# A change to a kernel

A Trainium2 kernel in raw Bass for eight cores. Each change is traced through the code before it is run; then its result is given, and at the end why.

## The inputs

From the reference program:

~~~python
D_MODEL = 1024
BATCH = 8
SEQ = 2048
DEPTH = 1
DEC_BATCH = 128
DEC_SEQ = 4
PAST_LEN = 16384
PAGE_SIZE = 128
N_META = 16
MIX_W = D_MODEL
POOL_W = MIX_W // 2
CONV_W = MIX_W - POOL_W
POOL_WINDOWS = (2, 4, 8, 16)
N_POOL_GROUPS = len(POOL_WINDOWS)
POOL_GC = POOL_W // N_POOL_GROUPS
POOL_BUF = max(POOL_WINDOWS) - 1
CONV_K = 3
D_FF = 2816
EPS = 1e-6
kernel_name = "hybrid_pool_shortconv_convffn_step"
def setup_inputs(seed: int = 0) -> dict:
    key = jax.random.key(seed)
    ks = jax.random.split(key, 20)
    n = jax.random.normal
    f32 = jnp.float32
    return {
        "x_prompt": n(ks[0], (BATCH, SEQ, D_MODEL), f32),
        "x_sample": n(ks[1], (DEC_BATCH, DEC_SEQ, D_MODEL), f32),
        "state_pool": n(ks[2], (DEPTH, DEC_BATCH, POOL_BUF, POOL_W), f32),
        "state_conv": n(ks[3], (DEPTH, DEC_BATCH, CONV_K - 1, CONV_W), f32),
        "state_ffn": n(ks[4], (DEPTH, DEC_BATCH, CONV_K - 1, 2 * D_FF), f32),
        "meta_tokens": n(ks[5], (N_META, D_MODEL), f32),
        "norm_mix": 1.0 + 0.05 * n(ks[6], (DEPTH, D_MODEL), f32),
        "w_in": n(ks[7], (DEPTH, D_MODEL, POOL_W + 3 * CONV_W), f32) * D_MODEL ** -0.5,
        "w_pool": n(ks[8], (DEPTH, N_POOL_GROUPS, POOL_GC, POOL_GC), f32) * POOL_GC ** -0.5,
        "pool_scale": 1.0 + 0.1 * n(ks[9], (DEPTH, POOL_W), f32),
        "conv_w": n(ks[10], (DEPTH, CONV_K, CONV_W), f32) * CONV_K ** -0.5,
        "w_out": n(ks[11], (DEPTH, MIX_W, D_MODEL), f32) * MIX_W ** -0.5,
        "norm_ffn": 1.0 + 0.05 * n(ks[12], (DEPTH, D_MODEL), f32),
        "w_up": n(ks[13], (DEPTH, D_MODEL, 2 * D_FF), f32) * D_MODEL ** -0.5,
        "ffn_conv_w": n(ks[14], (DEPTH, CONV_K, 2 * D_FF), f32) * CONV_K ** -0.5,
        "ffn_conv_b": 0.02 * n(ks[15], (DEPTH, 2 * D_FF), f32),
        "w_down": n(ks[16], (DEPTH, D_FF, D_MODEL), f32) * D_FF ** -0.5,
        "norm_final": 1.0 + 0.05 * n(ks[17], (D_MODEL,), f32),
    }
~~~

## The kernel

This version passes the check below. Parts that the changes do not touch are left out, as marked.

~~~python
from contextlib import ExitStack
import numpy as np
import concourse.bass as bass
import concourse.mybir as mybir
from concourse.bass_utils import run_bass_kernel_spmd
F32 = mybir.dt.float32
BF16 = mybir.dt.bfloat16
AF = mybir.ActivationFunctionType
ALU = mybir.AluOpType
D = 1024
NCORES = 8
SEQ = 2048
NMETA = 16
NSEQ = 16
# ... lines 15 to 19 left out
DFF = 2816
# ... lines 21 to 23 left out
TW = 512
WINDOWS = (2, 4, 8, 16)
# ... lines 26 to 31 left out
C_G1, C_G2, C_PS, C_CW, C_FW, C_FB, NCST = 0, 8, 16, 20, 32, 164, 208
ENGS = ("pe", "act", "dve", "pool", "sp")
SAME_ENG_DIST = 1 << 30
class Op:
    __slots__ = ("eng", "fn", "deps", "dsem", "idx", "pos", "sig", "signal")
    def __init__(self, eng, fn, deps, dsem, idx):
# ... lines 38 to 40 left out
        self.dsem = dsem
# ... lines 42 to 45 left out
class Prog:
# ... lines 47 to 50 left out
    def op(self, eng, fn, reads=(), writes=(), dsem=None):
        deps = set()
        for k in reads:
            w = self.last_writer.get(k)
            if w is not None:
                deps.add(w)
        for k in writes:
            w = self.last_writer.get(k)
            if w is not None:
                deps.add(w)
            deps.update(self.readers.get(k, ()))
        idx = len(self.ops)
        self.ops.append(Op(eng, fn, deps, dsem, idx))
        for k in reads:
            self.readers.setdefault(k, []).append(idx)
        for k in writes:
            self.last_writer[k] = idx
            self.readers[k] = []
        return idx
    def emit(self, nc, final_wait_ops=()):
# ... lines 71 to 75 left out
        for o in ops:
            for d in o.deps:
                p = ops[d]
                if p.dsem is not None:
# ... lines 80 to 88 left out
        for o in ops:
            if o.dsem is not None:
                if o.dsem not in cnt:
                    dsems.append(o.dsem)
                cnt[o.dsem] = cnt.get(o.dsem, 0) + 16
                o.sig = (o.dsem, cnt[o.dsem])
# ... lines 95 to 98 left out
        with ExitStack() as es:
# ... lines 100 to 103 left out
            def run_stream(ename, eng):
                waited = {}
                for o in streams[ename]:
                    need = {}
                    for d in o.deps:
# ... lines 109 to 111 left out
                        if p.dsem is None and p.eng == o.eng and (o.eng == "pe" or o.pos - p.pos > SAME_ENG_DIST):
# ... lines 113 to 116 left out
                    for s, v in need.items():
                        if waited.get(s, 0) < v:
# ... lines 119 to 121 left out
                    if o.sig is not None:
                        ins.then_inc(sems[o.sig[0]], 16 if o.dsem is not None else 1)
                if ename == "sp":
                    for d in final_wait_ops:
                        s, v = ops[d].sig
                        if waited.get(s, 0) < v:
# ... lines 128 to 144 left out
def build_nc():
# ... lines 146 to 156 left out
    cst = din("cst", [128, NCST])
    gfin = din("gfin", [128, D])
    st_pool = din("st_pool", [128, 4 * NSEQ * 15])
    st_conv = din("st_conv", [128, 4 * NSEQ * 2])
# ... lines 161 to 169 left out
    P = Prog()
    finals = []
    with ExitStack() as es:
# ... lines 173 to 178 left out
        w_down_sb = sb("w_down_sb", [128, NFF, D], BF16)
# ... lines 180 to 187 left out
        xrot = [sb(f"xrot{i}", [128, D]) for i in range(2)]
        hbuf = [sb(f"hbuf{i}", [128, D], BF16) for i in range(3)]
        hT = sb("hT", [128, 8, TW], BF16)
        aT = sb("aT", [128, 8, TW], BF16)
# ... lines 192 to 195 left out
        def sm(shape, keys, dt=F32):
# ... lines 197 to 222 left out
        stc_sb = sb("stc_sb", [128, 4, NSEQ, 2])[:]
# ... lines 224 to 239 left out
        Usave = sb("Usave", [128, 4, 15])
# ... lines 241 to 255 left out
        CV = [carve(514) for _ in range(2)]
        TT = [carve(512) for _ in range(2)]
# ... lines 258 to 270 left out
        T1SET = dict(U=U2, AB=AB2, GC=GC2, TT=TT2, tag="2", wd=[("wdown", q) for q in range(7, 11)])
# ... lines 272 to 275 left out
        def aT_of(s):
            if s == 1:
                return hT, lambda k, i: ("hT", i)
            return aT, lambda k, i: ("aT", k, i)
        EsV = Esave[:].rearrange("p (h c) t -> p h c t", h=2)
        G = [psum(f"G{i}", [128, TW]) for i in range(6)]
        TR = [psum(f"TR{i}", [128, 8, 128], BF16) for i in range(2)]
        TRF = [TR[i][:].rearrange("p a b -> p (a b)").bitcast(F32) for i in range(2)]
        NG = len(G)
# ... lines 285 to 287 left out
        gfree = list(range(NG))
        gref = {}
        def galloc(nref=1):
            assert gfree, "out of PSUM banks (program-order allocation)"
# ... lines 292 to 294 left out
        def gdone(i):
            gref[i] -= 1
            assert gref[i] >= 0
            if gref[i] == 0:
                gfree.append(i)
        def gk(g):
            return ("G", g)
        def gt(g):
            return ("Gt", g)
        def sub(g, k):
            return G[g][:, k * NSM:(k + 1) * NSM]
        S1T = ["arS1_dve", "arS1_pe", "arS1_pool"]
        S3T = ["arS3_act", "arS3_pool"]
        def cc(col):
            return cst_sb[:, col:col + 1]
# ... lines 310 to 314 left out
        x1 = [x1b[:, i, :] for i in range(4)] + [sm_arena[:, 0:D]]
# ... lines 316 to 318 left out
        def load_x1(s, i):
            r = xr_of(s, i)
            r0 = (s * 4 + i) * 128
            extra = []
            if r == NX - 1 and x1_first[0]:
                x1_first[0] = False
                extra = alias_keys_x
            P.op("sp", lambda e: e.dma_start(out=x1[r], in_=xp[r0:r0 + 128, :]),
                 writes=[("x1", r)] + extra, dsem=f"D_x1_{r}")
        load_x1(0, 0)
        P.op("sp", lambda e: e.dma_start(out=cst_sb[:], in_=cst[:, :]), writes=["cst"], dsem="D_cst")
# ... lines 330 to 335 stand in the diff
            return xt1[i - 2], [("wdown", 3 + i)]
# ... lines 337 to 348 stand in the diff
            P.op("sp", lambda e: e.dma_start(out=stf_sb.rearrange("p a b c -> p (a b c)"), in_=st_ffn[:, :]),
                 reads=[("aT", 5, 0)], writes=[("stf", c) for c in range(44)], dsem="D_stf")
        def load_gfin():
            P.op("sp", lambda e: e.dma_start(out=gfin_sb[:], in_=gfin[:, :]), writes=["gfin", ("smscr", 1), ("Um", 2), ("UsN", 2), ("UsH", 2)], dsem="D_gfin")
        def mk_consts(e):
            for g, w in enumerate(WINDOWS):
                e.memset(invcnt[:, g, w - 1:16], 1.0 / w)
                for t in range(w - 1):
                    e.memset(invcnt[:, g, t:t + 1], 1.0 / (t + 1))
# ... lines 358 to 371 left out
        wplan = list(range(NSLOT)) + list(range(8, NSLOT))
        for _ in range(NST - 2):
            wplan += list(range(NSLOT))
        resident = []
        def res_dma(dst, src, key, name):
            resident.append((dst, src, key, name))
        for q in range(4):
            res_dma(w_out_sb[:, 2 * q:2 * q + 2, :].rearrange("p a b -> p (a b)"),
                    w_out[:, q * 2 * D:(q + 1) * 2 * D], [("wo", 2 * q), ("wo", 2 * q + 1)], f"D_wout{q}")
# ... lines 381 to 395 stand in the diff
        alias_done = set()
        def pump(upto=None):
            while plan:
                kind, i = plan[-1]
                if upto is not None and kind == "w" and i >= upto:
                    return
                if kind == "r":
                    plan.pop()
                    dst, src, key, name = resident[i]
                    P.op("pool", lambda e, dst=dst, src=src: e.dma_start(out=dst, in_=src), writes=key, dsem=name)
                    continue
                if not free_slots:
                    return
                plan.pop()
                slot = free_slots.pop(0)
                slot_of[i] = slot
                extra = []
                if NW <= slot < TMP0 and slot not in alias_done:
                    alias_done.add(slot)
                    extra = alias_keys[slot]
# ... lines 416 to 431 stand in the diff
        def norm_stats(src, nrows, junk, junkkey, srckeys, power=False):
            n = nctr[0]
            nctr[0] += 1
            P.op("act", lambda e: e.activation(out=junk, in_=src, func=AF.Square, accum_out=ss_all[0:nrows, n:n + 1]),
                 reads=srckeys, writes=[("ss", n), junkkey])
            if power:
                P.op("pool", lambda e: e.tensor_scalar(out=rs_all[0:nrows, n:n + 1], in0=ss_all[0:nrows, n:n + 1],
                                                       scalar1=1.0 / D, scalar2=EPS, op0=ALU.mult, op1=ALU.add),
# ... lines 440 to 444 left out
            P.op("act", lambda e: e.activation(out=rs_all[0:nrows, n:n + 1], in_=ss_all[0:nrows, n:n + 1], func=AF.Sqrt,
                                               scale=1.0 / D, bias=epst[0:nrows, :]),
# ... lines 447 to 451 left out
        class Steps:
            def __init__(self, *fns):
                self.fns = list(fns)
            def step(self):
                self.fns.pop(0)()
# ... lines 457 to 459 left out
        def norm_transpose(src, nrows, srckeys, hb, hk, dstT, col0, gcol, dstkeys, power=False, act_scale=False):
            hbv = hb[0:nrows, :]
            n = norm_stats(src, nrows, hbv, hk, srckeys, power)
            def scale():
                if act_scale:
                    if not power:
                        norm_recip(n, nrows)
                    P.op("act", lambda e: e.activation(out=hbv, in_=src, func=AF.Copy, scale=rs_all[0:nrows, n:n + 1]),
                         reads=list(srckeys) + [("rs", n)], writes=[hk])
                    return
                if power:
                    P.op("dve", lambda e: e.tensor_scalar(out=hbv, in0=src, scalar1=rs_all[0:nrows, n:n + 1],
                                                          scalar2=None, op0=ALU.mult),
                         reads=list(srckeys) + [("rs", n)], writes=[hk])
                    return
                norm_recip(n, nrows)
                P.op("dve", lambda e: e.tensor_scalar(out=hbv, in0=src, scalar1=rs_all[0:nrows, n:n + 1], scalar2=None,
                                                      op0=ALU.mult),
                     reads=list(srckeys) + [("rs", n)], writes=[hk])
            def turn():
# ... lines 480 to 488 left out
                P.op("dve", lambda e: e.tensor_tensor(
                    out=dstT[:, :, col0:col0 + nrows], in0=tr[:, :, 0:nrows],
                    in1=cst_sb[:, gcol:gcol + 8].unsqueeze(2).to_broadcast([128, 8, nrows]), op=ALU.mult),
                    reads=[trk, "cst"], writes=dstkeys)
                if hk in HKI:
                    hfree.append(HKI[hk])
            return Steps(scale, turn)
# ... lines 496 to 504 left out
        def load_xrot(s, i):
            b = 4 * s + i
            P.op("sp", lambda e: e.dma_start(out=xrot[b % 2][:], in_=xp[b * 128:b * 128 + 128, :]),
                 writes=[("xrot", b % 2)], dsem=f"D_xrot{b % 2}")
        def norm1_block(s, i, power=False, act_scale=False):
            if s == 0:
                src, sk = x1[i], [("x1", i)]
            elif s == 1:
                src, sk = t1_src(i)
            else:
                b = 4 * s + i
                src, sk = xrot[b % 2][:], [("xrot", b % 2)]
            hb, hk = next_hb()
            dst, keys = hT_of(s)
            return norm_transpose(src, 128, sk, hb, hk, dst, i * 128, C_G1, keys(i), power, act_scale)
        def mm_feat(slot, half, rhsT, rhs_keys, ncols, out_ap, g, nk=8, c0=0):
            def f(e):
                for k in range(nk):
                    ins = e.matmul(out_ap, lhsT=wslot[slot][:, k, half * 128:(half + 1) * 128],
                                   rhs=rhsT[:, k, c0:c0 + ncols], start=(k == 0), stop=(k == nk - 1))
                return ins
            P.op("pe", f, reads=[("W", slot)] + rhs_keys, writes=[g] if isinstance(g, tuple) else [gk(g), gt(g)])
# ... lines 527 to 533 stand in the diff
            def __init__(self, s):
                self.s = s
                self.small = (s == 0)
                self.bs = T1SET if s == 1 else T0SET
                self.src, keys = hT_of(s)
                self.keys = keys
                self.hkeys = [k for i in range(4) for k in keys(i)]
                self.slots = {}
                self.hold = []
                self.banks = {}
                self.pi = 0
            def cols(self, pi, slot, c0, c1):
# ... lines 546 to 548 left out
                ks = [k for i in range(c0 // 128, c1 // 128) for k in self.keys(i)]
                for half in range(2):
                    mm_feat(slot, half, self.src, ks, c1 - c0, G[gg[half]][:, c0:c1], gg[half], c0=c0)
            def smalls(self, slot):
                i = trctr[0] % 2
                trctr[0] += 1
                for half in range(2):
                    mm_feat(slot, half, hTs, ["hTs"], NSM, TRF[i][:, half * NSM:(half + 1) * NSM], ("TR", i))
                return i
            def pair(self, slot, free):
                s, small, bs, pi = self.s, self.small, self.bs, self.pi
                self.pi += 1
                pair = S1_PAIRS[pi]
                if pi not in self.banks:
                    self.cols(pi, slot, 0, TW)
                gg = self.banks[pi]
                gsm = self.smalls(slot) if small else None
                for half, (kind, j) in enumerate(pair):
                    self.slots[(kind, j)] = (gg[half], gsm, half)
                if free:
                    release(slot)
                if bs["tag"]:
                    self.flush(pi)
                for half, (kind, j) in sorted(enumerate(pair), key=lambda t: POST_RANK[t[1][0], "v" in (pair[0][0], pair[1][0])]):
                    g = self.slots[(kind, j)][0]
                    if kind == "u":
                        main_u_out(j, g, bs)
                        rest = small_u(j, gsm, half) if small else None
                        fin_u = main_u(s, j, g, bs)
                        at = U_AT[min(s, 2)][j]
# ... lines 579 to 583 left out
                    elif kind == "gc":
                        gc_out(g, gsm if small else None, half, bs)
                    elif kind == "v":
                        rest = small_cv(j, gsm, half) if small else None
                        main_cv(s, j, g, bs)
                        if rest is not None:
                            rest()
                    elif kind == "gb":
                        bj = j % 2
                        dst, dk = aT_of(s)
                        P.op("dve", lambda e, g=g, j=j, bj=bj, dst=dst: e.tensor_tensor(
                            out=dst[:, 4 + j, :], in0=G[g][:, :], in1=bs["TT"][bj], op=ALU.mult),
                            reads=[gk(g), ("TT" + bs["tag"], bj)] + bs["wd"],
# ... lines 597 to 602 left out
                if not bs["tag"]:
# ... lines 604 to 611 left out
        def subT(i, half):
            return TRF[i][:, half * NSM:(half + 1) * NSM]
        def small_u(j, gsm, half):
            W = WINDOWS[j]
# ... lines 616 to 618 left out
            sp_ap = subT(gsm, half)
            P.op("act", lambda e: e.activation(out=um[:, 15:31], in_=sp_ap[:, 0:16], func=AF.Copy),
                 reads=[("TR", gsm), "zeros"], writes=[("Um", b), ("TRt", gsm)])
            P.op("act", lambda e: e.activation(out=us[:, :, 15:19], in_=v3(sp_ap[:, SOFF:NSM]), func=AF.Copy),
                 reads=[("TR", gsm)], writes=[("UsN", b), ("TRt", gsm)])
            P.op("act", lambda e: e.activation(out=Usave[:, j, :], in_=um[:, 16:31], func=AF.Copy),
                 reads=[("Um", b)], writes=[("Usave", j)])
            def rest():
# ... lines 627 to 633 left out
                while m < W:
                    lo = 15 - (W - 2 * m)
                    dst_m, dst_s = Am[sc][si % 2], As[sc][si % 2]
                    def f(e, cur_m=cur_m, cur_s=cur_s, dst_m=dst_m, dst_s=dst_s, m=m, lo=lo):
                        e.tensor_tensor(out=dst_m[:, lo:31], in0=cur_m[:, lo:31], in1=cur_m[:, lo - m:31 - m], op=ALU.add)
                        return e.tensor_tensor(out=dst_s[:, :, lo:19], in0=cur_s[:, :, lo:19],
                                               in1=cur_s[:, :, lo - m:19 - m], op=ALU.add)
# ... lines 641 to 644 left out
                P.op("pool", lambda e, cur_m=cur_m: e.tensor_tensor(out=cur_m[:, 15:31], in0=cur_m[:, 15:31],
                                                                  in1=invcnt[:, j, :], op=ALU.mult),
                     reads=[("smscr", sc), "invcnt"], writes=[("smscr", sc)])
                def comb(e, cur_m=cur_m, cur_s=cur_s):
                    e.tensor_tensor(out=aTs[:, j, 0:16], in0=cur_m[:, 15:31], in1=um[:, 15:31], op=ALU.subtract)
                    return e.scalar_tensor_tensor(out=v3(aTs[:, j, SOFF:NSM]), in0=cur_s[:, :, 15:19], scalar=1.0 / W,
                                                  in1=us[:, :, 15:19], op0=ALU.mult, op1=ALU.subtract)
# ... lines 652 to 656 left out
        def main_u_out(j, g, bs):
            b = j % 2
            u, tag = bs["U"][b], bs["tag"]
            P.op("act", lambda e: e.activation(out=u[:, 15:527], in_=G[g][:, :], func=AF.Copy),
                 reads=[gk(g)] + S3T + bs["wd"], writes=[("UN" + tag, b), gt(g)])
            gdone(g)
        def main_u(s, j, g, bs):
            W = WINDOWS[j]
            b = j % 2
            u, tag, ab = bs["U"][b], bs["tag"], "AB" + bs["tag"]
            dst_a, dk = aT_of(s)
            P.op("act", lambda e: e.activation(out=u[:, 0:15], in_=Usave[:, j, :], func=AF.Copy),
                 reads=[("Usave", j)] + S3T, writes=[("UH" + tag, b)])
            P.op("act", lambda e: e.activation(out=Usave[:, j, :], in_=u[:, 512:527], func=AF.Copy),
                 reads=[("UN" + tag, b)], writes=[("Usave", j), "arS1_pool"])
            uk = [("UH" + tag, b), ("UN" + tag, b)]
            cell = [u]
            def adds():
                cur = u
                m = 1
                si = 0
# ... lines 678 to 700 stand in the diff
                 reads=[gk(g)] + S3T + bs["wd"], writes=["GC" + bs["tag"], gt(g)])
            gdone(g)
            if gsm is not None:
                P.op("act", lambda e: e.activation(out=GCs[:, :], in_=subT(gsm, half), func=AF.Copy),
                     reads=[("TR", gsm)], writes=["GCs", ("TRt", gsm)])
        def small_cv(j, g_v, h_v):
            b = j % 2
            x = Xcv[b]
            t = Tcs[b]
            v_ap = subT(g_v, h_v)
            P.op("dve", lambda e: e.tensor_tensor(out=x[:, :, 2:6], in0=v3(v_ap), in1=v3(GCs[:, :]), op=ALU.mult),
                 reads=[("TR", g_v), "GCs"], writes=[("XcvN", b), ("TRt", g_v)])
            P.op("act", lambda e: e.activation(out=CVsave[:, j, :], in_=x[:, 3, 4:6], func=AF.Copy),
                 reads=[("XcvN", b)], writes=[("CVsave", j)])
            def rest():
                def hist(e):
                    e.tensor_copy(out=x[:, 1:5, 0:2], in_=x[:, 0:4, 4:6])
                    return e.tensor_copy(out=x[:, 5:NQ, 0:2], in_=stc_sb[:, j, :, :])
                P.op("dve", hist, reads=[("XcvN", b), ("stc", j), "zeros"], writes=[("XcvH", b)])
                P.op("pool", lambda e: e.tensor_copy(out=stc_sb[:, j, :, :], in_=x[:, 5:NQ, 4:6]),
                     reads=[("XcvN", b), ("XcvH", b)], writes=[("stc", j)])
                P.op("dve", lambda e: e.tensor_scalar(out=t[:], in0=x[:, :, 0:4], scalar1=cc(C_CW + 3 * j), scalar2=None,
                                                      op0=ALU.mult),
                     reads=[("XcvN", b), ("XcvH", b), "cst"], writes=[("Tcs", b)])
                P.op("dve", lambda e: e.scalar_tensor_tensor(out=t[:], in0=x[:, :, 1:5], scalar=cc(C_CW + 3 * j + 1),
                                                              in1=t[:], op0=ALU.mult, op1=ALU.add),
                     reads=[("XcvN", b), ("XcvH", b), ("Tcs", b)], writes=[("Tcs", b)])
                P.op("dve", lambda e: e.scalar_tensor_tensor(out=t[:], in0=x[:, :, 2:6], scalar=cc(C_CW + 3 * j + 2),
                                                              in1=t[:], op0=ALU.mult, op1=ALU.add),
                     reads=[("XcvN", b), ("Tcs", b)], writes=[("Tcs", b)])
            return rest
        def main_cv(s, j, g_v, bs):
            b = j % 2
            cv = CV[b]
            t = bs["TT"][b]
            gcb = bs["GC"][0]
            tk = ("TT" + bs["tag"], b)
            P.op("act", lambda e: e.activation(out=cv[:, 0:2], in_=CVsave[:, j, :], func=AF.Copy),
                 reads=[("CVsave", j)] + S3T, writes=[("CVH", b)])
            P.op("dve", lambda e: e.tensor_tensor(out=cv[:, 2:514], in0=G[g_v][:, :], in1=gcb, op=ALU.mult),
                 reads=[gk(g_v), "GC" + bs["tag"]] + S3T + bs["wd"], writes=[("CVN", b), gt(g_v), "arS1_dve"])
# ... lines 742 to 750 stand in the diff
            P.op("dve", lambda e: e.scalar_tensor_tensor(out=t, in0=cv[:, 2:514], scalar=cc(C_CW + 3 * j + 2), in1=t,
                                                          op0=ALU.mult, op1=ALU.add),
                 reads=[("CVN", b), tk] + bs["wd"], writes=[tk, "arS1_dve"])
        def mm_tok(lhsT_of_k, lkey_of_k, nrows, wsb, wkeys, korder, ngrp, ga, gb):
            nk = len(korder)
            per = (nk + ngrp - 1) // ngrp
            for gi in range(0, nk, per):
                ks = korder[gi:gi + per]
                def f(e, ks=ks, gi=gi):
                    for n, k in enumerate(ks):
                        first = (gi + n == 0)
                        lastk = (gi + n == nk - 1)
                        e.matmul(G[ga][0:nrows, :], lhsT=lhsT_of_k(k), rhs=wsb[:, k, 0:512], start=first, stop=lastk)
                        ins = e.matmul(G[gb][0:nrows, :], lhsT=lhsT_of_k(k), rhs=wsb[:, k, 512:1024],
                                       start=first, stop=lastk)
                    return ins
                P.op("pe", f, reads=[lkey_of_k(k) for k in ks] + list(wkeys), writes=[gk(ga), gk(gb), gt(ga), gt(gb)])
        def resid(dst, nrows, dkey, ga, gb):
            def f(e):
                e.tensor_tensor(out=dst[0:nrows, 0:512], in0=G[ga][0:nrows, :], in1=dst[0:nrows, 0:512], op=ALU.add)
                return e.tensor_tensor(out=dst[0:nrows, 512:1024], in0=G[gb][0:nrows, :], in1=dst[0:nrows, 512:1024],
# ... lines 772 to 777 left out
        def load_wpool():
            P.op("sp", lambda e: e.dma_start(out=wp_f32, in_=w_pool[:, :]), writes=[("actT", 16, i) for i in range(4)]
                 + [("actT", 17, i) for i in range(4)], dsem="D_wpool")
        def scale_wpool():
            for g in range(4):
                P.op("act", lambda e, g=g: e.activation(out=w_pool_sb[:, g, :], in_=wp_f32[:, g * 128:(g + 1) * 128],
                                                        func=AF.Copy, scale=cc(C_PS + g)),
                     reads=[("actT", 16, 0), ("actT", 17, 0), "cst"], writes=[("wpool", g)])
        def fold(g):
            gab = (galloc(), galloc())
            for h in range(2):
                P.op("pe", lambda e, h=h: e.matmul(G[gab[h]][:, :], lhsT=w_pool_sb[:, g, :],
                                                   rhs=w_out_sb[:, g, h * 512:(h + 1) * 512], start=True, stop=True),
                     reads=[("wpool", g), ("wo", g)], writes=[gk(gab[h]), gt(gab[h])])
            P.op("act", lambda e: e.activation(out=w_out_sb[:, g, 0:512], in_=G[gab[0]][:, :], func=AF.Copy),
                 reads=[gk(gab[0])], writes=[("wo", g), gt(gab[0])])
            P.op("act", lambda e: e.activation(out=w_out_sb[:, g, 512:1024], in_=G[gab[1]][:, :], func=AF.Copy),
# ... lines 795 to 797 left out
        WDOWN_KEYS = [("wdown", q) for q in range(11)]
        def mm_part(lhsT_of_k, lkey_of_k, nrows, wsb, wkeys, ks, first, last, ga, gb):
            def f(e):
                for n, k in enumerate(ks):
                    st, sp = first and n == 0, last and n == len(ks) - 1
                    e.matmul(G[ga][0:nrows, :], lhsT=lhsT_of_k(k), rhs=wsb[:, k, 0:512], start=st, stop=sp)
                    ins = e.matmul(G[gb][0:nrows, :], lhsT=lhsT_of_k(k), rhs=wsb[:, k, 512:1024], start=st, stop=sp)
                return ins
            P.op("pe", f, reads=[lkey_of_k(k) for k in ks] + list(wkeys), writes=[gk(ga), gk(gb), gt(ga), gt(gb)])
        def s2_mm(s, i, ks, first, last, gab):
            src, key = aT_of(s)
            mm_part(lambda k: src[:, k, i * 128:(i + 1) * 128], lambda k: key(k, i), 128, w_out_sb,
# ... lines 810 to 820 left out
        def s2_small_mm(mid):
            ga, gb = galloc(), galloc()
            ks = S2_KORDER[:5]
            mm_part(lambda k: aTs[:, k, 0:NSM], lambda k: ("aTs", k), NSM, w_out_sb, WOUT_KEYS, ks, True, False, ga, gb)
            mid()
            ks = S2_KORDER[5:]
            mm_part(lambda k: aTs[:, k, 0:NSM], lambda k: ("aTs", k), NSM, w_out_sb, WOUT_KEYS, ks, False, True, ga, gb)
            return ga, gb
# ... lines 829 to 833 left out
        def stage3(s, hook=None):
            small = (s == 0)
            last = (s == NST - 1)
            akeys = [("aT", k, i) for k in range(8) for i in range(4)]
# ... lines 838 to 840 left out
            def small_mm(slot):
                i = trctr[0] % 2
                trctr[0] += 1
                for half in range(2):
                    mm_feat(slot, half, aTs, askeys, NSM, TRF[i][:, half * NSM:(half + 1) * NSM], ("TR", i))
                return i
            def post(j, gs, gsm):
# ... lines 848 to 855 left out
                for h in range(2):
                    c, g = cs[h], gs[h]
                    P.op("act", lambda e, tp=tp, g=g, c=c, h=h: e.activation(
                        out=tp[:, h, 2:514], in_=G[g][:, :], func=AF.Identity, scale=cc(C_FW + 3 * c), bias=cc(C_FB + c)),
                        reads=[gk(g), "cst"] + S1T, writes=[kb[h], kt[h], gt(g)])
                def tail():
                    P.op("act", lambda e: e.activation(out=EsV[:, :, j, :], in_=tp[:, :, 512:514], func=AF.Copy),
# ... lines 863 to 865 left out
                    P.op("pool", lambda e: e.tensor_tensor(out=actT[:, j, :], in0=tp[:, 1, 0:512], in1=tp[:, 0, 0:512],
                                                           op=ALU.mult),
                         reads=kh + kb, writes=[("actT", j, i) for i in range(4)] + ["arS3_pool"])
                def rest(gsm=gsm):
                    nonlocal prev_tail
                    if small:
# ... lines 872 to 874 left out
                        P.op("act", lambda e: e.activation(
                            out=tp[:, :, 0:2], in_=tsm[:, :, NMETA // 4, 0:2], func=AF.Copy),
                            reads=[(ktt, 0), (ktt, 1)] + S1T, writes=kh)
                    else:
                        P.op("act", lambda e: e.activation(out=tp[:, :, 0:2], in_=EsV[:, :, j, :], func=AF.Copy),
# ... lines 880 to 882 left out
                    for h in range(2):
                        c, g = cs[h], gs[h]
                        P.op("dve", lambda e, g=g, c=c, h=h: e.scalar_tensor_tensor(
                            out=tp[:, h, 1:513], in0=G[g][:, :], scalar=cc(C_FW + 3 * c + 1), in1=tp[:, h, 1:513],
                            op0=ALU.mult, op1=ALU.add),
                            reads=[gk(g), kh[h], kb[h], kt[h], "cst"], writes=[kh[h], kb[h], kt[h], gt(g)])
                    for h in range(2):
                        c, g = cs[h], gs[h]
                        if last:
                            P.op("dve", lambda e, g=g, c=c: e.tensor_copy(out=OFp[:, c, :], in_=G[g][:, 510:512]),
                                 reads=[gk(g)], writes=[("OFp", c), gt(g)])
                        P.op("dve", lambda e, g=g, c=c, h=h: e.scalar_tensor_tensor(
                            out=tp[:, h, 0:512], in0=G[g][:, :], scalar=cc(C_FW + 3 * c + 2), in1=tp[:, h, 0:512],
                            op0=ALU.mult, op1=ALU.add),
                            reads=[gk(g), kh[h], kb[h], "cst"], writes=[kh[h], kb[h], gt(g)])
                        gdone(g)
                    prev_tail = tail
                    if small:
                        if j + 1 < NFF:
                            small_B(j + 1)
                        small_C(j)
                return rest
            for j in range(NFF):
                slot = nslot
# ... lines 907 to 918 stand in the diff
                for half in range(2):
                    mm_feat(slot, half, aT, akeys, TW, G[gs[half]][:, :], gs[half])
                if small and j == 1:
                    rest = post(j, gs, None)
                    hook(1)
                    small_A(0, small_mm(slot0))
                    release(slot0)
                    small_B(0)
                    rest0(small_mm(slot))
                    nslot = next_weights()
                    gsm = small_mm(nslot)
                    release(slot)
# ... lines 931 to 937 left out
                release(slot)
                post(j, gs, gsm)()
# ... lines 940 to 945 left out
        def small_A(j, gsm):
            x, t, kx, kxh, ktt, cs = small_bufs(j)
            P.op("act", lambda e: e.activation(out=x[:, :, :, 2:6],
                                               in_=TRF[gsm][:, 0:2 * NSM].rearrange("p (h q t) -> p h q t", h=2, t=4),
                                               func=AF.Copy),
# ... lines 951 to 957 left out
        def small_B(j):
            x, t, kx, kxh, ktt, cs = small_bufs(j)
            for h in range(2):
                c = cs[h]
                if h == 1:
                    fn = lambda e, c=c: e.activation(out=t[:, 1], in_=x[:, 1, :, 0:4], func=AF.Identity,
                                                     scale=cc(C_FW + 3 * c), bias=cc(C_FB + c))
                else:
                    fn = lambda e, c=c: e.tensor_scalar(out=t[:, 0], in0=x[:, 0, :, 0:4], scalar1=cc(C_FW + 3 * c),
                                                        scalar2=cc(C_FB + c), op0=ALU.mult, op1=ALU.add)
                P.op(("pool", "act")[h], fn,
                     reads=[kx, kxh, "cst"], writes=[(ktt, h)])
            for tap in (1, 2):
                for h in range(2):
                    c = cs[h]
                    P.op("dve", lambda e, h=h, c=c, tap=tap: e.scalar_tensor_tensor(
                        out=t[:, h], in0=x[:, h, :, tap:tap + 4], scalar=cc(C_FW + 3 * c + tap), in1=t[:, h],
                        op0=ALU.mult, op1=ALU.add),
                        reads=[kx, kxh, (ktt, h), "cst"], writes=[(ktt, h)])
        def small_C(j):
# ... lines 978 to 980 left out
            P.op("pool", lambda e: e.tensor_tensor(out=v3(actTs[:, j, :]), in0=t[:, 1], in1=t[:, 0], op=ALU.mult),
                 reads=[(ktt, 0), (ktt, 1)], writes=[("actTs", j)])
        def final_norm_store(dst, nrows, dkey, junk, junkkey, out_ap, src_rows, dsem):
            n = norm_stats(dst[0:nrows, :], nrows, junk, junkkey, [dkey])
            def out():
# ... lines 986 to 989 left out
                lo, hi = src_rows
                finals.append(P.op("sp", lambda e: e.dma_start(out=out_ap, in_=dst[lo:hi, :]), reads=[dkey], dsem=dsem))
# ... lines 992 to 1006 left out
        def s4_last(s, i):
# ... lines 1008 to 1034 left out
            P.op("act", lambda e: e.activation(out=rs_all[:, n:n + 1], in_=ss_all[:, n + 1:n + 2], func=AF.Sqrt,
                                               scale=1.0 / D, bias=ss_all[:, n:n + 1]),
                 reads=[("ss", n), ("ss", n + 1)], writes=[("rs", n)])
            norm_recip(n, 128)
            for h, eng in ((0, "sp"), (1, "act")):
# ... lines 1040 to 1044 left out
                finals.append(P.op(eng, lambda e, hs_=hs_: e.dma_start(out=yp[r0:r0 + 128, hs_], in_=x[:, hs_]),
                                   reads=[kk], dsem=f"D_yl{h}"))
# ... lines 1047 to 1051 left out
        def window(s):
# ... lines 1053 to 1076 left out
            n2 = []
# ... lines 1078 to 1087 left out
            n2[3].step()
            n2[2].step()
            s4_mm(3, ALLK[8:16], False, False, gab)
            n2[3].step()
            s4_mm(3, ALLK[16:NFF], False, True, gab)
            return lambda: s4_post(s, 3, gab)()
        def window0():
# ... lines 1095 to 1097 left out
            n2 = [s2_post(1, 0, g2)]
            gabs = [(galloc(), galloc()) for _ in range(2)]
            for i in range(2):
                s4_mm(i, ALLK[0:NFF - 3], True, False, gabs[i])
                if i == 0:
                    n2[0].step()
# ... lines 1104 to 1108 left out
            n2[0].step()
# ... lines 1110 to 1113 left out
            pump()
            for i in range(1, 4):
                n2.append(s2_block(1, i))
                if i >= 2:
                    n2[i - 1].step()
                if i >= 3:
                    n2[i - 2].step()
# ... lines 1121 to 1124 left out
            n2[3].step()
            n2[2].step()
            s4_mm(3, ALLK[8:16], False, False, gab)
            n2[3].step()
            s4_mm(3, ALLK[16:NFF], False, True, gab)
            return lambda: s4_post(s, 3, gab)()
        def sample_state_outputs_s1():
            finals.append(P.op("sp", lambda e: e.dma_start(out=o_pool_s[:, :], in_=stp_sb.rearrange("p a b c -> p (a b c)")),
                               reads=[("stp", j) for j in range(4)], dsem="D_o4"))
            finals.append(P.op("sp", lambda e: e.dma_start(out=o_conv_s[:, :], in_=stc_sb.rearrange("p a b c -> p (a b c)")),
                               reads=[("stc", j) for j in range(4)], dsem="D_o5"))
        def sample_state_outputs():
            finals.append(P.op("sp", lambda e: e.dma_start(out=o_ffn_s[:, :], in_=stf_sb.rearrange("p a b c -> p (a b c)")),
                               reads=[("stf", c) for c in range(44)], dsem="D_o6"))
        def prompt_state_outputs():
            finals.append(P.op("sp", lambda e: e.dma_start(out=o_pool_p[:, :], in_=Usave[:].rearrange("p a b -> p (a b)")),
                               reads=[("Usave", j) for j in range(4)], dsem="D_o1"))
            finals.append(P.op("sp", lambda e: e.dma_start(out=o_conv_p[:, :], in_=CVsave[:].rearrange("p a b -> p (a b)")),
                               reads=[("CVsave", j) for j in range(4)], dsem="D_o2"))
            finals.append(P.op("sp", lambda e: e.dma_start(out=o_ffn_p[:, :], in_=OFp[:].rearrange("p a b -> p (a b)")),
                               reads=[("OFp", c) for c in range(44)], dsem="D_o3"))
        P.op("dve", lambda e: e.memset(epst[:], EPS), writes=["epst"])
        P.op("dve", lambda e: e.memset(mhalf[:], -0.5), writes=["mhalf"])
        P.op("act", lambda e: e.activation(out=ss_all[:, 63:64], in_=epst[:], func=AF.Sqrt), reads=["epst"],
             writes=[("ss", 63)])
# ... lines 1150 to 1158 stand in the diff
                    ins = e.matmul(G[5][:, 0:128], lhsT=ident[:], rhs=ident[:], start=True, stop=True)
                return ins
            P.op("pe", f, reads=["ident"], writes=[gk(5), gt(5)])
        keep_busy(48)
        nb = [norm1_block(0, 0), norm1_block(0, 1)]
        nb[0].step()
        nb[1].step()
        nb[0].step()
        keep_busy(8)
# ... lines 1168 to 1173 left out
        S, T = Stage1(0), Stage1(1)
# ... lines 1175 to 1189 left out
        def S_main(pi):
            ws.append(next_weights())
            S.cols(pi, ws[pi], 0, TW)
# ... lines 1193 to 1203 left out
        nt[3].step()
        S_main(3)
        S_pair()
        nt[2].step()
        nt[3].step()
        S.flush(2.5)
        scale_wpool()
        S_pair()
        S_pair()
# ... lines 1213 to 1218 stand in the diff
        load_states_s3()
        load_x1(1, 0)
        T_pair()
        fold(3)
        T_pair()
        n2 = [s2_block(0, 0)]
        T_pair()
        n2.append(s2_block(0, 1))
        n2[0].step()
        T_pair()
        n2[0].step()
        n2.append(s2_block(0, 2))
        n2[1].step()
        n2.append(s2_block(0, 3))
# ... lines 1233 to 1242 stand in the diff
        def n1_scale(i):
            n1s[i].step()
            load_xrot(2 if i < 2 else 3, (i + 2) % 4)
        def n1_turn(i):
            n1s[i].step()
        N1_AT = {}
        for i, j0 in ((0, 2), (1, 4), (2, 9), (3, 11)):
            for fn, dj in ((n1_start, 0), (n1_scale, 2), (n1_turn, 4)):
                N1_AT.setdefault(j0 + dj, []).append((fn, i))
# ... lines 1252 to 1258 stand in the diff
            for fn, i in N1_AT.get(j, ()):
                fn(i)
        for s in range(NST):
            last = (s == NST - 1)
            if s == 0:
                stage3(0, s3_hook)
                sample_state_outputs()
                window0()()
                continue
# ... lines 1268 to 1283 left out
        P.emit(nc, final_wait_ops=finals)
# ... lines 1285 to 1288 left out
def kernel(x_prompt, x_sample, state_pool, state_conv, state_ffn, meta_tokens,
# ... lines 1290 to 1295 left out
    cst = np.zeros((128, NCST), np.float32)
    cst[:, C_G1:C_G1 + 8] = _col(norm_mix[0], 8)
    cst[:, C_G2:C_G2 + 8] = _col(norm_ffn[0], 8)
    cst[:, C_PS:C_PS + 4] = _col(pool_scale[0], 4)
    cw = f(conv_w)[0]
    cst[:, C_CW:C_CW + 12] = cw.reshape(3, 4, 128).transpose(2, 1, 0).reshape(128, 12)
    fw = f(ffn_conv_w)[0]
    cst[:, C_FW:C_FW + 132] = fw.reshape(3, 44, 128).transpose(2, 1, 0).reshape(128, 132)
    cst[:, C_FB:C_FB + 44] = _col(f(ffn_conv_b)[0], 44)
# ... lines 1305 to 1307 left out
    for i, pair in enumerate(S1_PAIRS_G):
        for h, (kind, j) in enumerate(pair):
            c0 = S1_COL[kind] + 128 * j
            w_str[i, :, :, h * 128:(h + 1) * 128] = wi0[:, :, c0:c0 + 128].transpose(1, 0, 2)
    for j in range(NFF):
        for h in range(2):
            c0 = h * DFF + 128 * j
            w_str[8 + j, :, :, h * 128:(h + 1) * 128] = wu0[:, :, c0:c0 + 128].transpose(1, 0, 2)
# ... lines 1316 to 1352 left out
    return tuple(np.ascontiguousarray(o.astype(np.float32)) for o in outs)
~~~

## The check

Each version is built for the chip and then run in the instruction-level simulator with its race detector on. The run must end, and the outputs must be finite and agree with the reference within bounds. A version can fail by a data race, a semaphore race, a deadlock, NaN or inf, wrong values, a read of memory that it has not written, or a refusal by the build. The simulator fills memory that was never written with NaN and refuses most reads of bytes that still belong to an earlier tile.

## Change 1, to the kernel above

~~~diff
--- before.py
+++ after.py
@@ -330,6 +330,8 @@
         for i in range(1, 4):
             load_x1(0, i)
         P.op("sp", lambda e: e.dma_start(out=xs_sb[0:NSM, :], in_=xsm[:, :]), writes=["xs"], dsem="D_xs")
+        P.op("sp", lambda e: e.dma_start(out=stc_sb.rearrange("p a b c -> p (a b c)"), in_=st_conv[:, :]),
+             writes=[("stc", j) for j in range(4)], dsem="D_stc")
         def t1_src(i):
             if i < 2:
                 return xrot[i][:], [("xrot", i)]
@@ -337,12 +339,10 @@
         def load_t1(i):
             dst, keys = t1_src(i)
             P.op("sp", lambda e: e.dma_start(out=dst, in_=xp[(4 + i) * 128:(5 + i) * 128, :]),
-                 reads=[("W", 1)], writes=keys, dsem=f"D_xt1_{i}")
+                 reads=[("W", i // 2)], writes=keys, dsem=f"D_xt1_{i}")
         def load_states_s1():
             for i in range(4):
                 load_t1(i)
-            P.op("sp", lambda e: e.dma_start(out=stc_sb.rearrange("p a b c -> p (a b c)"), in_=st_conv[:, :]),
-                 writes=[("stc", j) for j in range(4)], dsem="D_stc")
             P.op("sp", lambda e: e.dma_start(out=stp_sb.rearrange("p a b c -> p (a b c)"), in_=st_pool[:, :]),
                  writes=[("stp", j) for j in range(4)], dsem="D_stp")
         def load_states_s3():
@@ -381,15 +381,16 @@
         for q in range(11):
             res_dma(w_down_sb[:, 2 * q:2 * q + 2, :].rearrange("p a b -> p (a b)"),
                     w_down[:, q * 2 * D:(q + 1) * 2 * D], [("wdown", q)], f"D_wdown{q}")
-        RES_AFTER = {3: (0, 1), 5: (2, 3), 7: (4,), 13: (9,), 15: (10,), 17: (11,), 20: (12,), 23: (13,), 26: (14,)}
+        RES_AFTER = {4: (0, 1), 5: (2, 3), 7: (4,)}
         TMP0 = NW + 7
+        LATE = list(range(9, 15))
         TMP_RES = {TMP0 + i: 5 + i for i in range(4)}
-        W_AFTER_X = {0: 0, 1: 2}
+        W_AFTER = {0: [("x1", 0)], 1: [("x1", 2)], 2: [("W", 1)], 3: [("xrot", 1)], 4: [("wdown", 6)]}
         plan = []
         for wi in range(len(wplan)):
             plan.append(("w", wi))
             plan += [("r", r) for r in RES_AFTER.get(wi, ())]
-        assert sorted([i for k, i in plan if k == "r"] + list(TMP_RES.values())) == list(range(len(resident)))
+        assert sorted([i for k, i in plan if k == "r"] + list(TMP_RES.values()) + LATE) == list(range(len(resident)))
         plan.reverse()
         free_slots = list(range(NW)) + list(TMP_RES)
         slot_of = {}
@@ -416,16 +417,18 @@
                 t = wplan[i]
                 P.op("pool", lambda e, slot=slot, t=t: e.dma_start(
                     out=wslot[slot].rearrange("p a b -> p (a b)"), in_=w_str[t, :, :]),
-                    reads=[("x1", W_AFTER_X[i])] if i in W_AFTER_X else [], writes=[("W", slot)] + extra, dsem=f"D_w{slot}")
+                    reads=W_AFTER.get(i, []), writes=[("W", slot)] + extra, dsem=f"D_w{slot}")
         wuse = [0]
         def next_weights():
             wi = wuse[0]
             wuse[0] += 1
             return slot_of[wi]
+        def load_res(r, extra=()):
+            dst, src, key, name = resident[r]
+            P.op("pool", lambda e: e.dma_start(out=dst, in_=src), writes=key + list(extra), dsem=name)
         def release(slot):
             if slot in TMP_RES:
-                dst, src, key, name = resident[TMP_RES[slot]]
-                P.op("pool", lambda e: e.dma_start(out=dst, in_=src), writes=key + [("W", slot)], dsem=name)
+                load_res(TMP_RES[slot], [("W", slot)])
                 return
             free_slots.append(slot)
             pump()
@@ -527,7 +530,7 @@
         S1_PAIRS = S1_PAIRS_G
         POST_RANK = {("u", False): 0, ("u", True): 0, ("gb", True): 1, ("v", True): 2, ("gc", True): 3, ("gc", False): 1,
                      ("gb", False): 2}
-        U_AT = ({3: (2.5, 1, 4), 2: (3, 2, 5), 1: (4, 4, 8), 0: (7, 7, 8)}, {3: (1,), 2: (2,), 1: (4,), 0: (8,)},
+        U_AT = ({3: (2.5, 1, 4), 2: (4, 2, 5), 1: (5, 4, 8), 0: (7, 7, 8)}, {3: (1,), 2: (2,), 1: (4,), 0: (8,)},
                 {3: (0,), 2: (1,), 1: (4,), 0: (7,)})
         T0SET = dict(U=U, AB=AB, GC=GC, TT=TT, tag="", wd=[])
         class Stage1:
@@ -678,23 +681,20 @@
                 while m < W:
                     lo = 15 - (W - 2 * m)
                     dst = bs["AB"][si % 2]
-                    P.op("pool" if tag else "dve", lambda e, cur=cur, dst=dst, m=m, lo=lo: e.tensor_tensor(
+                    P.op("dve", lambda e, cur=cur, dst=dst, m=m, lo=lo: e.tensor_tensor(
                         out=dst[:, lo:527], in0=cur[:, lo:527], in1=cur[:, lo - m:527 - m], op=ALU.add),
-                        reads=uk + [ab] + S3T + bs["wd"], writes=[ab] + ([] if tag else ["arS1_dve"]))
+                        reads=uk + [ab] + S3T + bs["wd"], writes=[ab, "arS1_dve"])
                     cur = dst
                     m *= 2
                     si += 1
                 cell[0] = cur
             def sums():
-                if not tag:
-                    adds()
+                adds()
                 cur = cell[0]
                 P.op("dve", lambda e: e.scalar_tensor_tensor(
                     out=dst_a[:, j, :], in0=cur[:, 15:527], scalar=1.0 / W, in1=u[:, 15:527], op0=ALU.mult,
                     op1=ALU.subtract),
                     reads=[ab, ("UN" + tag, b)] + S3T + bs["wd"], writes=[dk(j, i) for i in range(4)] + ["arS1_dve"])
-            if tag:
-                adds()
             return sums
         def gc_out(g, gsm, half, bs):
             P.op("act", lambda e: e.activation(out=bs["GC"][0], in_=G[g][:, :], func=AF.Copy),
@@ -742,9 +742,13 @@
             gdone(g_v)
             P.op("act", lambda e: e.activation(out=CVsave[:, j, :], in_=cv[:, 512:514], func=AF.Copy),
                  reads=[("CVN", b)], writes=[("CVsave", j), "arS1_pool"])
-            P.op("dve", lambda e: e.tensor_scalar(out=t, in0=cv[:, 0:512], scalar1=cc(C_CW + 3 * j), scalar2=None,
-                                                  op0=ALU.mult),
-                 reads=[("CVN", b), ("CVH", b), "cst"] + S3T + bs["wd"], writes=[tk])
+            if s < 2:
+                P.op("act", lambda e: e.activation(out=t, in_=cv[:, 0:512], func=AF.Copy, scale=cc(C_CW + 3 * j)),
+                     reads=[("CVN", b), ("CVH", b), "cst"] + S3T + bs["wd"], writes=[tk])
+            else:
+                P.op("dve", lambda e: e.tensor_scalar(out=t, in0=cv[:, 0:512], scalar1=cc(C_CW + 3 * j), scalar2=None,
+                                                      op0=ALU.mult),
+                     reads=[("CVN", b), ("CVH", b), "cst"] + S3T + bs["wd"], writes=[tk])
             P.op("dve", lambda e: e.scalar_tensor_tensor(out=t, in0=cv[:, 1:513], scalar=cc(C_CW + 3 * j + 1), in1=t,
                                                           op0=ALU.mult, op1=ALU.add),
                  reads=[("CVN", b), ("CVH", b), tk] + bs["wd"], writes=[tk])
@@ -907,12 +911,8 @@
                 gs = [galloc(), galloc()]
                 if small and j == 0:
                     for half in range(2):
-                        mm_feat(slot, half, aT, [("aT", k, i) for k in range(8) for i in range(3)], 384,
-                                G[gs[half]][:, 0:384], gs[half])
+                        mm_feat(slot, half, aT, akeys, TW, G[gs[half]][:, :], gs[half])
                     hook(0)
-                    for half in range(2):
-                        mm_feat(slot, half, aT, [("aT", k, 3) for k in range(8)], 128,
-                                G[gs[half]][:, 384:512], gs[half], c0=384)
                     slot0, rest0 = slot, post(0, gs, None)
                     nslot = next_weights()
                     continue
@@ -1150,9 +1150,10 @@
         mk_ident()
         pump(1)
         P.op("pool", mk_consts, writes=["invcnt", "zeros", ("smscr", 1), ("Um", 2)] + [("aTs", k) for k in range(8)])
-        pump()
+        pump(2)
         load_states_s1()
         load_wpool()
+        pump()
         def keep_busy(n):
             def f(e):
                 for _ in range(n):
@@ -1213,6 +1214,9 @@
         for i in range(3):
             T_pair()
             fold(i)
+            if i == 0:
+                load_res(9)
+                load_res(10)
             S_pair()
         S.flush(8)
         sample_state_outputs_s1()
@@ -1233,10 +1237,13 @@
         n2[1].step()
         n2[2].step()
         T_pair()
+        n2[3].step()
+        n2[2].step()
         load_gfin()
-        gab_s = s2_small_mm(n2[2].step)
-        n2[3].step()
+        gab_s = s2_small_mm(n2[3].step)
         T.flush(8)
+        for r in LATE[2:]:
+            load_res(r)
         n1s = {}
         def n1_start(i):
             n1s[i] = norm1_block(2, i, True, True)
@@ -1252,7 +1259,6 @@
         def s3_hook(j):
             if j == 0:
                 n2.append(s2_small_post(*gab_s))
-                n2[3]()
             elif j == 1:
                 n2[4]()
         def n1_hook(j):
~~~

### Trace

1. The hunks, in diff order.
- The `stc_sb` load moves ahead of the t1 loads on sp, with its own semaphore `D_stc`.
- `load_t1(i)` reads `("W", i // 2)` instead of `("W", 1)`.
- `RES_AFTER` shrinks to {4, 5, 7}, `LATE` = 9..14 appears, and `W_AFTER` gates weight loads 0..4.
- `load_res` is factored out of `release`.
- `U_AT[0]` flushes u2 at 4 and u1 at 5.
- `adds()` moves from pool to dve for the tagged set and is deferred into `sums`.
- The first conv tap goes to act for s < 2.
- Stage 3 j=0 becomes one 512-column pass per half.
- `pump(2)`, `load_states_s1()`, `load_wpool()`, `pump()` is the new start order.
- `load_res(9)` and `load_res(10)` come after `fold(0)`, and 11..14 after `T.flush(8)`.
- The `n2[3]` steps move before stage 3, and `n2[3]()` leaves the hook.

2. The `stc` move. The writer is recorded under `("stc", 0..3)` before `small_cv` reads `("stc", j)`. `stc_sb` is a separate `sb` tensor, and nothing touches it earlier in the printed lines. Closed.

3. Do the key dependencies exist when recorded? `pump(1)` issues w0 and `pump(2)` issues w1, stopping at `i >= upto`. With `free_slots` in order, they take slots 0 and 1. `load_t1(0)` and `load_t1(1)` then read `("W",0)`; `load_t1(2)` and `load_t1(3)` read `("W",1)`. Both keys have writers. The t1 loads write xrot 0, xrot 1, wdown 5 and wdown 6. In the following `pump()`, w2 reads `("W",1)`, w3 reads `("xrot",1)`, and w4 reads `("wdown",6)`. All have writers.

4. Can this gate chain cycle? w0 waits x1[0], and w1 waits x1[2]. Both come from sp DMAs issued with no pool dependency. xt1 0 and 1 wait w0; xt1 2 and 3 wait w1. Then w2, w3 and w4 wait those. On pool the order is w0, consts, w1, w2, w3, w4. On sp all x1 loads precede the t1 loads. Each edge points backwards in program order, so no cycle forms. Each transfer has its own semaphore (`D_w{slot}`, `D_xt1_i`); a slot refill is ordered by its `W` key. The Trainium skill's DMA page warns against two in-flight DMAs sharing a semaphore; none do here.

5. Resident count. Residents are 4 for w_out and 11 for w_down: 0..14. The plan holds 0..4, `TMP_RES` 5..8 and `LATE` 9..14. The assert holds. Resident 4+q is `("wdown", q)`, so 9 and 10 are q = 5 and 6, and 11..14 are q = 7..10.

6. Is `load_res(9)`/`(10)` too early for xt1? Those buffers are read through `t1_src` keys wdown 5 and 6, by the norm statistics and scale ops. `nt[3].step()` has run twice before the `T_pair` loop, and the DMA writes those same keys, so it waits for the recorded readers. w4 also reads `("wdown",6)`, which only adds a wait. The sizes agree: 2 × 1024 bf16 is 4096 bytes, equal to 1024 fp32. Closed.

7. Is `load_res(11..14)` too early for T1SET, keyed `wd` = wdown 7..10? The readers declaring `bs["wd"]` are `main_u_out`, `adds`, `sums`, `gc_out`, the product into cv, the taps, and gb. The last deferred u (j=0) is released by `T.flush(8)`, and the loads follow it. The head copy `u[:, 0:15]` lacks `wd`, but `adds` reads `("UH2", b)` and declares `wd`, so it is covered transitively.

8. One access lacks both: `Usave[:, j, :]` from `u[:, 512:527]` on act, reading only `("UN2", b)`. Does anything order it before the overwriting DMA? `adds` waits on the UN and UH writers, not on this copy. A later act op with `wd` would cover it, as the Trainium skill says ScalarE's queue is strict FIFO. For u3, u2 and u1 such ops follow: later `main_u_out` and `gc_out`. For u0 it depends on whether u0 shares or precedes a pair with v: POST_RANK runs u before v, and the new `activation(out=t, ... scale=...)` for s < 2 reads `wd` on act afterwards. `S1_PAIRS_G` is left out, so whether the final pair is u0 with gb cannot be settled. In that case this copy is followed only by whatever act ops the left-out lines contribute. This remains the open item.

9. The `adds` move. `adds` in `sums` runs in order on dve, writing `ab` under a key and reading `uk`. Can a u buffer be overwritten before a deferred sum? For T, u3 (b=1) flushes at 1, u2 (b=0) at 2, and u1 (b=1) at 4, each before the next same-parity u, as the unchanged schedule had for the final combine reading `u`. For S, u2 moves to 4 and u1 to 5. u0 shares b=0 with u2 and flushes at 7; even if overwritten late, the keys order the engines, but program order must have u2's sum first. The `U_AT[2]` value of 7 for u0 is consistent with a late pair; the pair list itself is left out.

10. `AB2` is shared by both parities. Formerly the pool chain and the dve combine interleaved through `ab`. Now one closure emits both, so no other u's chain falls between. dve on SBUF fp32 or bf16 operands is legal.

11. First tap on act. `activation(out=t, in_=cv[:,0:512], func=AF.Copy, scale=cc(...))` computes scale × in, and a [128,1] scale is legal and already used in `scale_wpool`. Its reads include CVN, CVH, cst, S3T and wd; it writes `tk`. The next dve tap reads `tk`. The earlier gb reader of the same TT is in `readers(tk)`. The untagged t lacks an arS1 token, but the last tap writes `arS1_dve` after it. Closed.

12. `n2[3]`. `Steps(scale, turn)` has two steps. `n2[3].step` is now called once after the last T_pair and once as `mid`; the hook's `n2[3]()` is gone and index 4 is still the small post, appended in `s3_hook(0)`. `n2[2]` also gets its two. So all `aT` columns, 384..511 included, are written before stage 3 reads `akeys`.

13. Stage 3 j=0: 512 fp32 columns fill one bank exactly, with start on k=0 clearing it once. Previously two starts hit one bank; this is simpler. `gs` are two separate banks.

14. `load_wpool()` precedes the final `pump()`. It writes actT 16 and 17; `scale_wpool` is later. Slots in `NW <= slot < TMP0` take `alias_keys`, and are not in the initial `free_slots`. Residents 0 and 1 (wo 0..3) follow w4, before `fold`. No conflict.

15. Weighing: gates, counts, step calls and keys close. The riskiest new access is the early overwrite of wdown 7..10, closed for nearly all users by `bs["wd"]` and for the Usave copy by a later act op if one follows. A pass is the likelier forecast, with a data race on that copy as the main alternative.

Verdict before the run: it passes the check (chance of passing: 73 in 100).

### Result

The version failed with a data race.

~~~text
RaceCondition: Single-core race (core 0)
WRITE(w_down_sb) without proper synchronization with prior op READ(w_down_sb) which is Activation instruction #117, but this WRITE is only synchronized with Activation instructions through #116. The current op is SDMA packets on SWDGE queue 0 (qPoolDynamic) engines 0,1,2,3,4,5,6,7,8,9,10,11,12,13,14,15 (#23 on engine 0).
Prior Instruction I-4633 : ACT Activation out=[dt.float32@Usave_set:[[60, 128], [1, 15]]] in=[dt.float32@w_down_sb_set+7680:[[11264, 128], [1, 15]], 0, 1, 0] func=ActivationFunctionType.Copy  update:S[E_act]++1
Current Instruction I-7895 :  PL DMACopy out=[dt.bfloat16@w_down_sb_set+14336:[[22528, 128], [1, 2048]]] in=[dt.float32@w_down_set+14336:[[22528, 128], [1, 2048]]] queue=qPoolDynamic mode=Copy oob_is_err=True cce_op=AluOpType.bypass single_packet=False ant_dge_precooked=False  update:S[D_wdown7]+=16
~~~

## Trying a fix

Step 8 found this. ACT #117 reads `w_down_sb` at fp32 offset 7680, which is `u[:, 512:527]` of u0; the `D_wdown7` write waits only through #116. The copy must declare `bs["wd"]`. Step 7's head copy omits it too and is mended alike.

~~~diff
--- before.py
+++ after.py
@@ -670,7 +670,7 @@
             dst_a, dk = aT_of(s)
             P.op("act", lambda e: e.activation(out=u[:, 0:15], in_=Usave[:, j, :], func=AF.Copy),
-                 reads=[("Usave", j)] + S3T, writes=[("UH" + tag, b)])
+                 reads=[("Usave", j)] + S3T + bs["wd"], writes=[("UH" + tag, b)])
             P.op("act", lambda e: e.activation(out=Usave[:, j, :], in_=u[:, 512:527], func=AF.Copy),
-                 reads=[("UN" + tag, b)], writes=[("Usave", j), "arS1_pool"])
+                 reads=[("UN" + tag, b)] + bs["wd"], writes=[("Usave", j), "arS1_pool"])
             uk = [("UH" + tag, b), ("UN" + tag, b)]
             cell = [u]
~~~

Both copies become recorded readers of wdown 7 to 10, so `load_res(11)` must wait for ACT #117 as well. For the untagged set `wd` is empty and nothing changes. The added waits point only to earlier writers, so no cycle can form, and no space or semaphore is added. The remaining risk is a later fault that this race hid, in the moved `n2[3]` steps or in left-out lines that touch the same bytes. Chance of passing: 90 in 100.

The patched version passed the check.

The run confirms that the order missing at the `Usave` copy was the reported race; nothing ran on a chip. The patch cures it. No run tested the head copy's key alone, and the dve chain already covered it. "The copy must declare `bs["wd"]`" is too strong, since a key shared with the load would also order them. "The added waits point only to earlier writers" is false: the deciding wait points from the load to an earlier reader.

## Why change 1 failed

`P.op` builds waits from keys alone, so a load into aliased memory waits for a reader only if they share a key or another wait covers that reader.

In the earlier kernel the same copy stood unguarded, but resident 11 followed weight 17 in `RES_AFTER`, likely behind waits on later work. The new `for r in LATE[2:]` puts it right after `T.flush(8)`.

On a chip. The missing wait is real there. The Trainium skill's overview calls unsynchronised access to the same memory a real hazard. A late copy would put weight bytes into the pool history. The window is probably narrow (not run).

The trace in hindsight. Step 8 found the right copy, then left it open: "cannot be settled". Step 15 turned that into "by a later act op if one follows". The printed lines point to the answer, although the pair list is left out. `gb` multiplies `bs["TT"][bj]`, which `v` fills, and `POST_RANK` places `("gb", True): 1` before `("v", True): 2`, so `gb` shares a pair only with a later `v`. The last `gb` therefore has no `v` beside it, and `gc` must precede its `v`, so its partner is a `u` or another `gb`. `U_AT` gives u0 the last positions, 7 and 8, so the last pair is likely u0 with `gb`. In that pair the only printed post work after u0 is `gb` on dve, so likely no later ACT operation declares `bs["wd"]` before the loads.

Step 7 listed the readers that declare the key, and step 8 rightly added one that does not. The resident count of step 5 holds, as do steps 4, 6 and 12. The patched version showed no second fault.

To carry over. When a load into aliased memory is moved earlier, list every reader and writer of the alias and require the load's own key, or a proven wait that covers it, for each. A chain on another engine covers such an operation only if it waits for it or for a later one of the same engine.
